# A change to a kernel

A Trainium2 kernel in Tile for eight cores. Each change is traced through the code before it is run; then its result is given, and at the end why.

## The inputs

From the reference program:

~~~python
D_MODEL = 1024
BATCH = 1
SEQ = 512
DEPTH = 2
GRID_W = 64
CTX_LEN = 256
HEAD_DIM = 64
ATTN_W = D_MODEL // 2
N_Q_HEADS = ATTN_W // HEAD_DIM
N_KV_HEADS = max(1, N_Q_HEADS // 4)
GQA_GROUP = N_Q_HEADS // N_KV_HEADS
KV_W = N_KV_HEADS * HEAD_DIM
ROPE_AXIS_DIM = HEAD_DIM // 2
ROPE_THETA = 10000.0
Q_BLOCK = 128
FOURIER_W = D_MODEL // 4
FOURIER_GROUPS = 4
FOURIER_GROUP_DIM = FOURIER_W // FOURIER_GROUPS
HYENA_W = D_MODEL - ATTN_W - FOURIER_W
HYENA_BANDS = 16
HYENA_EMB = 1 + 2 * HYENA_BANDS
HYENA_FILTER_W = 64
HYENA_FAST_DECAY = 0.3
HYENA_SLOW_DECAY = 1.5
HYENA_TARGET = 1e-2
MIX_W = ATTN_W + FOURIER_W + HYENA_W
Q0 = 0
K0 = ATTN_W
V0 = K0 + KV_W
F0 = V0 + KV_W
H0 = F0 + FOURIER_W
IN_W = H0 + 3 * HYENA_W
D_FF = int(math.ceil(8 * D_MODEL / 3 / 128)) * 128
NORM_EPS = 1e-6
kernel_name = 'hybrid_attn_fourier_hyena_dit'
~~~

The reference program's inputs, by name, type and shape, before any split over the cores:

~~~text
x: bfloat16 [1, 512, 1024]
c: bfloat16 [1, 1024]
ctx: bfloat16 [1, 256, 1024]
c_ctx: bfloat16 [1024]
w_mod: bfloat16 [2, 1024, 6144]
b_mod: bfloat16 [2, 6144]
g_pre_mix: bfloat16 [2, 1024]
g_post_mix: bfloat16 [2, 1024]
g_pre_ffn: bfloat16 [2, 1024]
g_post_ffn: bfloat16 [2, 1024]
w_in: bfloat16 [2, 1024, 1792]
g_q: bfloat16 [2, 64]
g_k: bfloat16 [2, 64]
w_fourier: bfloat16 [2, 256, 256]
w_hy_conv: bfloat16 [2, 3, 768]
b_hy_conv: bfloat16 [2, 768]
hy_w1: bfloat16 [2, 33, 64]
hy_b1: bfloat16 [2, 64]
hy_fr1: bfloat16 [2, 64]
hy_w2: bfloat16 [2, 64, 64]
hy_b2: bfloat16 [2, 64]
hy_fr2: bfloat16 [2, 64]
hy_w3: bfloat16 [2, 64, 512]
hy_bias: bfloat16 [2, 256]
w_out: bfloat16 [2, 1024, 1024]
w_up: bfloat16 [2, 1024, 5632]
w_ffn_conv: bfloat16 [2, 3, 5632]
b_ffn_conv: bfloat16 [2, 5632]
w_down: bfloat16 [2, 2816, 1024]
~~~

## The kernel

This version passes the check below. Parts that the changes do not touch are left out, as marked.

~~~python
import math
import ml_dtypes
import numpy as np
from concourse import bass, mybir
F32 = mybir.dt.float32
F16 = mybir.dt.float16
BF16 = mybir.dt.bfloat16
AF = mybir.ActivationFunctionType
OP = mybir.AluOpType
AX = mybir.AxisListType
GROUPS = [list(range(8))]
EPS = 1e-6
def input_shard_spec():
    return {}
def make_constants():
    L = 512
    n = np.arange(L, dtype=np.float64)
    fa = 2 * np.pi * np.outer(n, n + 0.5) / 1024.0
    fd = np.stack([np.cos(fa), -np.sin(fa)], axis=1).reshape(4, 128, 2, L).transpose(1, 0, 2, 3)
    odd = 2 * np.pi * np.outer(n + 0.5, n + 0.5) / 1024.0
    sc = np.stack([np.cos(odd), np.sin(odd)], axis=1)
    sc = sc.reshape(4, 128, 2, L).transpose(1, 0, 2, 3)
# ... lines 23 to 55 left out
    return dict(
# ... lines 57 to 62 left out
        fd=c(fd).astype(np.float16),
        ident=np.eye(128, dtype=f32).astype(ml_dtypes.bfloat16),
    )
def kernel(tc, ins, outs):
    nc = tc.nc
    out = outs[0]
    pid = nc.partition_id()
    const = {k: nc.inline_tensor(v, name="k_" + k) for k, v in make_constants().items()}
    ds = bass.ds
    V, S, P, T, D = nc.vector, nc.scalar, nc.gpsimd, nc.tensor, nc.sync
# ... lines 73 to 78 left out
    ):
        def mm(name, dtype=F32):
            return ps.tile([128, 512 if dtype == F32 else 1024], dtype, tag="mm", bufs=4, name=name)
        def big(name):
            return ps.tile([128, 1024], F32, tag="big", bufs=2, name=name)
        def warm(n):
            pw = mm("p_warm")
            for _ in range(n):
                T.matmul(pw[:], ones16[:], zeros[:], start=True, stop=True)
        def half(name):
            return ps.tile([128, 512], F32, tag="big", bufs=2, name=name)
        hold = [None]
        box = {}
        def after(token):
            hold[0] = token
        def behind(token, inst):
            if token is not None:
                tc.add_manual_dep(
                    inst.ins,
                    token.ins.name,
                    mybir.DependencyInfo(mybir.DependencyClass.Sync, mybir.DependencyReason.DATA),
                    reason="behind an arrival",
                )
        loaded = [None]
        def load(out, in_, eng=None):
            inst = (eng or D).dma_start(out=out, in_=in_)
            if hold[0] is not None:
                tc.add_manual_dep(
                    inst.ins,
                    hold[0].ins.name,
                    mybir.DependencyInfo(mybir.DependencyClass.Sync, mybir.DependencyReason.DATA),
                    reason="loads leave the queues to the exchange",
                )
            loaded[0] = inst
        def load_wmod(l, c0, c1, tag, bufs):
            w = wts.tile([128, 2048 if tag == "wf" else 8192], BF16, tag=tag, bufs=bufs, name="wmod")
            return w[:, 0 : c1 - c0], ins["w_mod"][l, ds(pid * 128, 128), c0:c1]
        def load_win(l):
            wa = wts.tile([128, 8, 256], BF16, tag="wa", bufs=1, name="wa")
            wh = wts.tile([128, 8, 96], BF16, tag="wh", bufs=1, name="wh")
            return wa, wh
        def start_win(l, w, part=(0, 1)):
            wa, wh = w
            src = ins["w_in"][l, :, :].rearrange("(k p) n -> p k n", p=128)
            if 0 in part:
                load(out=wa[:, :, 0:64], in_=src[:, :, ds(pid * 64, 64)])
                load(out=wa[:, :, 64:128], in_=src[:, :, ds((pid // 4) * 64 + 512, 64)])
                load(out=wa[:, :, 128:192], in_=src[:, :, ds((pid // 4) * 64 + 640, 64)])
                load(out=wa[:, :, 192:256], in_=src[:, :, ds((pid // 2) * 64 + 768, 64)])
            if 1 in part:
                for n in range(3):
                    load(out=wh[:, :, 32 * n : 32 * n + 32], in_=src[:, :, ds(pid * 32 + 1024 + 256 * n, 32)])
        idb = cst.tile([128, 128], BF16, name="idb")
        r0 = cst.tile([2, 128], BF16, name="r0")
        rm = cst.tile([96, 128], BF16, name="rm")
        ra = cst.tile([16, 128], BF16, name="ra")
        rb = cst.tile([48, 128], BF16, name="rb")
        rhy = cst.tile([4, 128], BF16, name="rhy")
        xob = act.tile([96, 1024], BF16, name="xob")
        wma, wma_src = load_wmod(0, 0, 2048, "wf", 1)
        first = cst.tile([1, 2], F32, name="first")
        P.memset(first[:], 0.0)
        startup = tc.manual_schedule(
            engines={
                mybir.EngineType.DVE,
                mybir.EngineType.Activation,
                mybir.EngineType.PE,
                mybir.EngineType.Pool,
            }
        )
        startup.__enter__()
        S.activation(first[:, 0:1], first[:, 1:2], AF.Silu)
        load(out=idb[:], in_=const["ident"][:, :], eng=S)
        load(out=r0[0:1, :], in_=ins["c"][0:1, ds(pid * 128, 128)], eng=S)
        load(out=r0[1:2, :], in_=ins["c_ctx"][ds(pid * 128, 128)].unsqueeze(0), eng=S)
        load(out=wma, in_=wma_src)
        load(out=xob[0:64, :], in_=ins["x"][0, ds(pid * 64, 64), :])
        load(out=xob[64:96, :], in_=ins["ctx"][0, ds(pid * 32, 32), :])
        zt = act.tile([66, 768], F16, name="zt", tag="sq", bufs=1)
        w1b = cst.tile([66, 2, 64], BF16, name="w1b")
        load(out=zt[:], in_=const["z"][:, :])
        for h in range(2):
            load(out=w1b[33 * h : 33 * h + 33], in_=ins["hy_w1"][:, :, :].rearrange("l e f -> e l f"))
        csl = cst.tile([128, 2], F16, name="csl")
        p = mm("p_r0", BF16)
        T.transpose(p[:, 0:2], r0[:], idb[0:2, 0:2])
        S.activation(csl[:], p[:, 0:2], AF.Silu)
        for n, name in enumerate(("hy_b1", "hy_fr1", "hy_b2", "hy_fr2")):
            load(out=rhy[n : n + 1, :], in_=ins[name][:, :].rearrange("l f -> (l f)").unsqueeze(0), eng=S)
        load(out=rm[:], in_=ins["b_mod"][:, :].rearrange("l (s p) -> (l s) p", p=128))
        load(out=ra[:], in_=ins["g_pre_mix"][:, :].rearrange("l (j p) -> (l j) p", p=128))
        w_in = [load_win(0), None]
        HY = 0
        w2d = cst.tile([128, 128], BF16, name="w2d")
        P.memset(w2d[:], 0.0)
        for l in range(2):
            load(out=w2d[64 * l : 64 * l + 64, 64 * l : 64 * l + 64], in_=ins["hy_w2"][l, :, :])
        start_win(0, w_in[0], (0,))
        w3b = cst.tile([128, 2, 32], BF16, name="w3b")
        dec = cst.tile([128, 6, 2, 32], F32, name="dec")
        hyb = cst.tile([128, 2, 32], BF16, name="hyb")
        sc = cst.tile([128, 4, 2, 512], F16, name="sc")
        rope = cst.tile([128, 2, 6, 64], F16, name="rope")
        gqk = cst.tile([128, 2, 2, 64], BF16, name="gqk")
        rh = cst.tile([8, 96], BF16, name="rh")
        cs = cst.tile([128, 4, 2, 512], F16, name="cs")
        fd = wts.tile([128, 4, 2, 512], F16, tag="wu", bufs=1, name="fd")
        ch = cst.tile([128, 32], F16, name="ch")
        rf = cst.tile([16, 352], BF16, name="rf")
        load(
            out=dec[:].rearrange("p t h c -> p (t h c)"),
            in_=const["dec"][ds(pid, 1), :, :, :, :].rearrange("o p t h c -> p (o t h c)"),
        )
        w3src = ins["hy_w3"][:, :, :].rearrange("l e f -> (l e) f")
        load(out=w3b[:, 0, :], in_=w3src[:, ds(pid * 32, 32)])
        load(out=w3b[:, 1, :], in_=w3src[:, ds(pid * 32 + 256, 32)])
        load(out=rope[:], in_=const["rope"][:, :, :, :])
        for q, name in enumerate(("g_q", "g_k")):
            load(out=gqk[:, :, q, :], in_=ins[name][:, :].partition_broadcast(128))
        load(out=rh[0:6, :].rearrange("a (g c) -> a g c", g=3), in_=ins["w_hy_conv"][:, :, :].rearrange("l t (g c) -> (l t) g c", g=3)[:, :, ds(pid * 32, 32)])
        load(out=rh[6:8, :].rearrange("a (g c) -> a g c", g=3), in_=ins["b_hy_conv"][:, :].rearrange("l (g c) -> l g c", g=3)[:, :, ds(pid * 32, 32)])
        ident = cst.tile([128, 128], F32, name="ident")
        V.tensor_copy(ident[:], idb[:])
        id16 = cst.tile([128, 128], F16, name="id16")
        V.tensor_copy(id16[:], idb[:])
        mhalf = cst.tile([128, 16], F32, name="mhalf")
        P.memset(mhalf[:], -0.5)
        ones16 = cst.tile([128, 128], F16, name="ones16")
        P.memset(ones16[:], 1.0)
        zeros = cst.tile([128, 512], F16, name="zeros")
        P.memset(zeros[:], 0.0)
        eps = cst.tile([128, 1], F32, name="eps")
        P.memset(eps[:], EPS)
        onesb = cst.tile([128, 128], BF16, name="onesb")
        P.memset(onesb[:], 1.0)
        ones32 = cst.tile([96, 128], F32, name="ones32")
        P.memset(ones32[:], 1.0)
        def modulate_start(parts, every, meanwhile=lambda: None):
            p, cols, mine = modulate_mm(parts)
            return modulate_send(parts, every, cols, mine, meanwhile)
        def modulate_mm(parts):
            p = mm("p_mod")
            cols = sum(w.shape[1] // 128 for _, _, w in parts)
            mine = cst.tile([128, 2 * cols], F32, name=f"mine{cols}")
# ... lines 223 to 231 left out
        def modulate_send(parts, every, cols, mine, meanwhile=lambda: None):
            ef = every[:, :, 0 : 2 * cols]
            with tc.collective(replica_groups=GROUPS, shared_outs=[ef], sems=1) as cc:
                (recv,) = cc.sems
                inc = cc.remote_dma_broadcast_einops(ef, mine[:], remote_sem=recv, repeat="R p f -> S p R f")
                meanwhile()
                box["token"] = cc.wait_inc(recv, inc, acquire=[ef])
            return parts, cols, ef
        def modulate_finish(state):
            parts, cols, ef = state
            res = cst.tile([128, cols, 2], F32, name=f"res{cols}")
            V.tensor_reduce(res[:].rearrange("p c v -> p (c v)"), ef.rearrange("p r f -> p f r"), AX.X, OP.add)
            c0 = 0
            where = {}
            for l, s0, w in parts:
                n = w.shape[1] // 128
                for k in range(n // 8):
                    where[l, s0 + k] = res[:, c0 + 8 * k : c0 + 8 * k + 8, :]
                b = rmc[:, 48 * l + 8 * s0 : 48 * l + 8 * s0 + n].unsqueeze(2).to_broadcast([128, n, 2])
                V.tensor_tensor(res[:, c0 : c0 + n, :], res[:, c0 : c0 + n, :], b, OP.add)
                c0 += n
            return where
        def pre_gain(mod, l, s_sh, gain):
            g = cst.tile([128, 8, 2], F32, name="gsc", tag="gsc", bufs=4)
            gb = gain.unsqueeze(2).to_broadcast([128, 8, 2])
            V.scalar_tensor_tensor(g[:], mod[l, s_sh + 1], 1.0, gb, OP.add, OP.mult)
            return g, mod[l, s_sh]
        def post_gain(mod, l, s, gain):
            g = cst.tile([128, 8, 2], F32, name="gpo", tag="gpo", bufs=4)
            V.tensor_tensor(g[:], mod[l, s], gain.unsqueeze(2).to_broadcast([128, 8, 2]), OP.mult)
            return g
        xc = act.tile([128, 8, 96], F32, name="xc")
        gt = act.tile([128, 3, 8, 96], F16, name="gt")
        P.memset(gt[96:128, 2, :, :], 0.0)
        ssx = cst.tile([128, 96], F32, name="ssx")
        def over_j(ap, nj=8):
            return ap.unsqueeze(1).to_broadcast([128, nj, ap.shape[-1]])
        def side(ap, v, w):
            return ap[:, :, v : v + 1].to_broadcast([128, ap.shape[1], w])
        def col_sum(p1, col, sq, ntk, js=range(8), first=True, last=True):
            for j in js:
                T.matmul(
                    p1[0:ntk, col : col + 1], sq[:, j, 0:ntk], onesb[:, 0:1], start=first and j == js[0], stop=last and j == js[-1]
                )
        def rsqrt(src, ntk, name):
            r = wrk.tile([96, 1], F32, name="r", tag=name)
            V.tensor_scalar(r[0:ntk], src, 1.0 / 1024, EPS, OP.mult, OP.add)
            P.tensor_tensor(r[0:ntk], r[0:ntk], mhalf[0:ntk, 0:1], OP.pow)
            return r
        def spread(r, ntk, name):
            dg = wrk.tile([96, 96], F32, name="dg", tag="dg", bufs=1)
            V.tensor_scalar_mul(dg[0:ntk, 0:ntk], ident[0:ntk, 0:ntk], r[0:ntk])
            p2 = mm(name)
            T.matmul(p2[:, 0:ntk], ones32[0:ntk, :], dg[0:ntk, 0:ntk], start=True, stop=True)
            return p2
        NJ = 6
        def exchange(ox, oc, meanwhile=lambda: None):
            hx = act.tile([128, 8, 512], F16, tag="hx", bufs=1, name="hx")
            hc = act.tile([128, 8, 256], F16, tag="hc", bufs=1, name="hc")
            sends = [(hx[:, 0:4], ox[:, 0:4]), (hx[:, 4:8], ox[:, 4:8])]
            if oc is not None:
                sends.append((hc[:], oc[:]))
            with tc.collective(replica_groups=GROUPS, shared_outs=[d for d, _ in sends], sems=len(sends)) as cc:
                incs = [
                    cc.remote_dma_broadcast_einops(
                        d.rearrange("p j (r t) -> p j r t", r=8), o, remote_sem=sem, repeat="R p j t -> S p j R t"
                    )
                    for (d, o), sem in zip(sends, cc.sems)
                ]
                meanwhile()
                for (d, _), sem, inc in zip(sends, cc.sems, incs):
                    box["token"] = cc.wait_inc(sem, inc, acquire=[d])
            return hx, hc
        def gained(pre, ntk):
            g = pre[0]
            xg = act.tile([128, 8, 96], F32, name="xg", tag="xg", bufs=1)
            P.tensor_tensor(xg[:, :, 0:64], xc[:, :, 0:64], side(g, 0, 64), OP.mult)
            if ntk == 96:
                P.tensor_tensor(xg[:, :, 64:96], xc[:, :, 64:96], side(g, 1, 32), OP.mult)
            return xg
        SPLIT = ((0, 5), (5, 8))
        def all_sum(p, sq, ntk, js=range(8), first=True, last=True):
            for j in js:
                T.matmul(p[:, 0:ntk], onesb[:], sq[:, j, 0:ntk], start=first and j == js[0], stop=last and j == js[-1])
        def norm_factor(src, ntk, name):
            r = wrk.tile([128, 96], F32, name="r", tag=name, bufs=1)
            S.activation(r[:, 0:ntk], src, AF.Abs_reciprocal_sqrt, bias=eps[:], scale=1.0 / 1024)
            return r
        def advance(halves, ga, pre, ntk, xg=None, dst=None, table=AF.Silu, meanwhile=lambda: None):
            with tc.manual_schedule(
                engines={mybir.EngineType.DVE, mybir.EngineType.Pool, mybir.EngineType.Activation, mybir.EngineType.PE}
            ):
                return advance_body(halves, ga, pre, ntk, xg, dst, table, meanwhile)
        def advance_body(halves, ga, pre, ntk, xg, dst, table, meanwhile):
            sq = act.tile([128, 8, 96], BF16, name="sqn", tag="sqn")
            m2 = act.tile([128, 8, 96], BF16, name="m2n", tag="m2", bufs=1)
            xm = act.tile([128, 8, 96], BF16, name="xmn", tag="qn", bufs=1)
            m = act.tile([128, 8, 96], F32, name="mres", tag="mres")
            p1 = mm("p_st")
            for a, (j0, j1) in enumerate(SPLIT):
                pv = halves[a][:, 0 : (j1 - j0) * ntk].rearrange("p (j t) -> p j t", t=ntk)
                js = slice(j0, j1)
                S.activation(sq[:, js, 0:ntk], pv, AF.Square)
                all_sum(p1, sq, ntk, range(j0, j1), a == 0, a == 1)
                V.tensor_tensor(m[:, js, 0:64], pv[:, :, 0:64], side(ga[:, js], 0, 64), OP.mult)
                if ntk == 96:
                    V.tensor_tensor(m[:, js, 64:96], pv[:, :, 64:96], side(ga[:, js], 1, 32), OP.mult)
            if dst is not None:
                r1 = norm_factor(p1[:, 0:ntk], ntk, "rs1")
                for js in (slice(0, 4), slice(4, 8)):
                    V.tensor_tensor(m[:, js, 0:64], m[:, js, 0:64], over_j(r1[:, 0:64], 4), OP.mult)
                    V.tensor_tensor(dst[:, js], xc[:, js, 0:64], m[:, js, 0:64], OP.add)
                return None
            p2 = mm("p_st2")
            p3 = mm("p_st3")
            for a, (j0, j1) in enumerate(SPLIT):
                js = slice(j0, j1)
                S.activation(m2[:, js, 0:ntk], m[:, js, 0:ntk], AF.Square)
                if a == 0:
                    r1 = norm_factor(p1[:, 0:ntk], ntk, "rs1")
                V.scalar_tensor_tensor(xm[:, js, 0:ntk], xc[:, js, 0:ntk], 2.0, m[:, js, 0:ntk], OP.mult, OP.mult)
                all_sum(p2, m2, ntk, range(j0, j1), a == 0, a == 1)
                all_sum(p3, xm, ntk, range(j0, j1), a == 0, a == 1)
            g, sh = pre
            vj, pj = slice(0, NJ), slice(NJ, 8)
            mg = act.tile([128, 8, 96], F32, name="mg", tag="m1", bufs=1)
            u = mg[:, pj, 0:64]
            q = mg[:, vj, 0:64]
            P.tensor_tensor(u, m[:, pj, 0:64], side(g[:, pj], 0, 64), OP.mult)
            V.tensor_tensor(q, m[:, vj, 0:64], side(g[:, vj], 0, 64), OP.mult)
            t = wrk.tile([128, 96], F32, name="t", tag="tss", bufs=1)
            V.tensor_tensor(t[:, 0:ntk], p2[:, 0:ntk], r1[:, 0:ntk], OP.mult)
            V.tensor_tensor(t[:, 0:ntk], p3[:, 0:ntk], t[:, 0:ntk], OP.add)
            V.tensor_tensor(t[:, 0:ntk], t[:, 0:ntk], r1[:, 0:ntk], OP.mult)
            V.tensor_tensor(ssx[:, 0:ntk], t[:, 0:ntk], ssx[:, 0:ntk], OP.add)
            r2 = norm_factor(ssx[:, 0:ntk], ntk, "rs2")
            P.tensor_tensor(u, u, over_j(r1[:, 0:64], 8 - NJ), OP.mult)
            P.tensor_tensor(u, u, xg[:, pj, 0:64], OP.add)
            V.tensor_tensor(q, q, over_j(r1[:, 0:64], NJ), OP.mult)
            V.tensor_tensor(q, q, xg[:, vj, 0:64], OP.add)
            warm(22)
            ox = act.tile([128, 8, 64], F16, name="ox", tag="ox", bufs=1)
            P.tensor_tensor(u, u, over_j(r2[:, 0:64], 8 - NJ), OP.mult)
            P.tensor_tensor(ox[:, pj], u, side(sh[:, pj], 0, 64), OP.add)
            for js in (slice(0, 4), slice(4, NJ)):
                q = mg[:, js, 0:64]
                V.tensor_tensor(q, q, over_j(r2[:, 0:64], js.stop - js.start), OP.mult)
                V.tensor_tensor(ox[:, js], q, side(sh[:, js], 0, 64), OP.add)
            oc = None
            if ntk == 96:
                oc = act.tile([128, 8, 32], F16, name="oc", tag="oc", bufs=1)
                q = mg[:, :, 64:96]
                V.tensor_tensor(q, m[:, :, 64:96], side(g, 1, 32), OP.mult)
                V.tensor_tensor(q, q, over_j(r1[:, 64:96]), OP.mult)
                V.tensor_tensor(q, q, xg[:, :, 64:96], OP.add)
                V.tensor_tensor(q, q, over_j(r2[:, 64:96]), OP.mult)
                V.tensor_tensor(oc[:], q, side(sh, 1, 32), OP.add)
            hx, hc = exchange(ox, oc)
            meanwhile()
            if table is not None:
                touch = cst.tile([1, 1], F32, name="touch", tag="touch", bufs=1)
                S.activation(touch[:], r2[0:1, 0:1], table)
            V.tensor_tensor(m[:, :, 0:ntk], m[:, :, 0:ntk], over_j(r1[:, 0:ntk]), OP.mult)
            V.tensor_tensor(xc[:, :, 0:ntk], xc[:, :, 0:ntk], m[:, :, 0:ntk], OP.add)
            return hx, hc
        def filter_hidden():
            rcb = cst.tile([128, 4], F32, name="rcy")
            p = mm("p_rhy", BF16)
            T.transpose(p[:, 0:4], rhy[:], idb[0:4, 0:4])
            V.tensor_copy(rcb[:], p[:, 0:4])
            fsc = cst.tile([128, 2], F32, name="fsc")
            V.tensor_scalar_mul(fsc[:, 0:1], rcb[:, HY + 1 : HY + 2], 1.0 / (2 * math.pi))
            V.tensor_scalar_mul(fsc[:, 1:2], rcb[:, HY + 3 : HY + 4], 1.0 / (2 * math.pi))
            magic = 12582912.0
            fsb = cst.tile([128, 2], F32, name="fsb")
            for stage in range(2):
                V.tensor_tensor(
                    fsb[:, stage : stage + 1], fsc[:, stage : stage + 1], rcb[:, HY + 2 * stage : HY + 1 + 2 * stage], OP.mult
                )
            h1 = act.tile([128, 768], F16, name="h1", tag="qn", bufs=1)
            h2 = wrk.tile([128, 768], F16, name="h2", tag="pr")
            w1s = w1b[:].rearrange("e l f -> e (l f)")
            pairs = ((w1s, zt, h1), (w2d[:], h1, h2))
            def hidden_stage(stage):
                w, src, dst = pairs[stage]
                pa = big("p_f")
                for lo, hi in ((0, 512), (512, 768)):
                    T.matmul(pa[:, lo:hi], w, src[:, lo:hi], start=True, stop=True)
                t = act.tile([128, 768], F32, name="ft", tag="m1", bufs=1)
                k = act.tile([128, 768], F32, name="fk", tag="m2", bufs=1)
                S.activation(
                    t[:], pa[:, 0:768], AF.Identity, bias=fsb[:, stage : stage + 1], scale=fsc[:, stage : stage + 1]
                )
                def last(eng=V):
                    eng.tensor_scalar(k[:], t[:], magic, magic, OP.add, OP.subtract)
                    eng.tensor_tensor(t[:], t[:], k[:], OP.subtract)
                    S.activation(dst[:], t[:], AF.Sin, scale=6.283185)
                return last
            return h2, hidden_stage
        def filter_taps(h2):
            pm = wrk.tile([128, 4, 3, 2, 32], F16, name="pm", tag="ptt")
            snorm = cst.tile([128, 3, 32], F32, name="snorm")
            abs_ = []
            def case_taps(case):
# ... lines 436 to 445 left out
                hd = wrk.tile([128, 4, 2, 32], F32, name="hd", tag="hd", bufs=3)
# ... lines 447 to 452 left out
                ab = wrk.tile([128, 4, 2, 32], F16, name="ab", tag="ab", bufs=3)
# ... lines 454 to 458 left out
        def filter_norms(taps):
            pm, snorm, abs_ = taps
            pn = mm("p_n")
            for case, (ab, nt) in enumerate(abs_):
                for t in range(2 * nt):
                    T.matmul(
# ... lines 465 to 472 left out
        def filter_spectra(pm):
            kr = cst.tile([128, 4, 3, 32], F32, name="kr")
            ki = cst.tile([128, 4, 3, 32], F32, name="ki")
            pfs = []
            for q in range(2):
                pf = mm("p_fd")
                for j in range(4):
                    for t in range(4):
                        na = 3 if t < 2 else 2
                        T.matmul(
                            pf[:, 96 * j : 96 * j + 32 * na],
                            fd[:, t, q, 128 * j : 128 * j + 128],
                            pm[:, t, 0:na, q, :],
                            start=t == 0,
                            stop=t == 3,
                        )
                pfs.append(pf)
            return kr, ki, pfs
        def spectra_scaled(snorm, kr, ki, pfs):
            sb = snorm[:].rearrange("p a c -> p (a c)").unsqueeze(1).to_broadcast([128, 4, 96])
            for k, pf in zip((kr, ki), pfs):
                V.tensor_tensor(
                    k[:].rearrange("p j a c -> p j (a c)"), pf[:, 0:384].rearrange("p (j f) -> p j f", j=4), sb, OP.mult
                )
            hyb32 = cst.tile([128, 2, 32], F32, name="hyb32")
            P.tensor_scalar(hyb32[:], hyb[:], 1.0 / 32.0, None, OP.mult)
            for case, l in enumerate((0, 1, 0)):
                P.tensor_tensor(
                    kr[:, :, case, :], kr[:, :, case, :], hyb32[:, l, :].unsqueeze(1).to_broadcast([128, 4, 32]), OP.add
                )
        def rope_tables(l, token=None):
            cg = cst.tile([128, 6, 2, 64], F32, name="cg", tag="cg", bufs=1)
            sg = cst.tile([128, 6, 2, 64], F32, name="sg", tag="sg", bufs=1)
            for q in range(2):
                g = gqk[:, l, q, :]
                behind(token, P.tensor_tensor(cg[:, :, q, :], rope[:, 0], g.unsqueeze(1).to_broadcast([128, 6, 64]), OP.mult))
                gh = g.rearrange("p (a h d) -> p a h d", a=2, h=2)
                so = sg[:, :, q, :].rearrange("p t (a h d) -> p t a h d", a=2, h=2)
                si = rope[:, 1].rearrange("p t (a h d) -> p t a h d", a=2, h=2)
                for h in range(2):
                    behind(token, P.tensor_tensor(
                        so[:, :, :, h, :],
                        si[:, :, :, h, :],
                        gh[:, :, 1 - h, :].unsqueeze(1).to_broadcast([128, 6, 2, 16]),
                        OP.mult,
                    ))
            return cg, sg
        pxt = mm("p_xt", BF16)
        for j in range(8):
            T.transpose(pxt[:, 96 * j : 96 * j + 96], xob[:, 128 * j : 128 * j + 128], idb[0:96, 0:96])
        every = act.tile([128, 8, 96], F32, name="everya", tag="gr", bufs=1)
        sq0 = act.tile([128, 8, 96], BF16, name="sqn", tag="sqn")
        ssq0 = cst.tile([96, 1], F32, name="ssq0")
        junk = act.tile([96, 1024], F16, name="junk", tag="m2", bufs=1)
        S.activation(junk[:], xob[:], AF.Square, accum_out=ssq0[:])
        rmc = cst.tile([128, 96], F32, name="rmc")
        rca = cst.tile([128, 16], F32, name="rca")
        xg = act.tile([128, 8, 96], F32, name="xg", tag="xg", bufs=1)
        def first_norm():
            r1 = rsqrt(ssq0[:], 96, "r1")
            box["h2"], hidden_stage = filter_hidden()
            V.tensor_copy(xc[:].rearrange("p j t -> p (j t)"), pxt[:, 0:768])
            box["r0"] = spread(r1, 96, "p_rb0")
            turn = hidden_stage(0)
            p = mm("p_rm", BF16)
            T.transpose(p[:, 0:96], rm[:], idb[0:96, 0:96])
            V.tensor_copy(rmc[:], p[:, 0:96])
            p = mm("p_ra", BF16)
            T.transpose(p[:, 0:16], ra[:], idb[0:16, 0:16])
            V.tensor_copy(rca[:], p[:, 0:16])
            V.tensor_tensor(xg[:], xc[:], over_j(box["r0"][:, 0:96]), OP.mult)
            turn(P)
            box["last"] = hidden_stage(1)
        mod = modulate_finish(modulate_start([(0, 0, wma)], every, first_norm))
        r = box["r0"]
        g0, sh0 = pre_gain(mod, 0, 0, rca[:, 0:8])
        ox = act.tile([128, 8, 64], F16, name="ox", tag="ox", bufs=1)
        oc = act.tile([128, 8, 32], F16, name="oc", tag="oc", bufs=1)
        for v, lo, hi, o, js in (
            (0, 0, 64, ox, slice(0, 4)),
            (0, 0, 64, ox, slice(4, 8)),
            (1, 64, 96, oc, slice(0, 8)),
        ):
            if v == 1:
                box["last"]()
            q = xg[:, js, lo:hi]
            V.tensor_tensor(q, q, side(g0[:, js], v, hi - lo), OP.mult)
            V.tensor_tensor(o[:, js], q, side(sh0[:, js], v, hi - lo), OP.add)
        hx, hc = exchange(ox, oc, lambda: box.update(rope=rope_tables(0)))
        cg, sg = box["rope"]
        S.activation(sq0[:], xc[:], AF.Square)
        p2 = mm("p_st")
        all_sum(p2, sq0, 96)
        S.copy(ssx[:], p2[:, 0:96])
        warm(8)
        taps, case_taps = filter_taps(box["h2"])
        for case in range(3):
            case_taps(case)
        box["taps"] = taps
        touch = cst.tile([1, 1], F32, name="touch", tag="touch", bufs=1)
        S.activation(touch[:], taps[2][2][0][0:1, 0, 0, 0:1], AF.Abs_reciprocal_sqrt)
        startup.__exit__(None, None, None)
        def load_wout(l):
            wo = wts.tile([128, 8, 1024], BF16, tag="wo", bufs=1, name="wo")
            wf = wts.tile([128, 2, 1024], BF16, tag="wf", bufs=1, name="wf")
            return wo, wf
        def start_wf(l, w):
            wo, wf = w
            load(out=wf[:], in_=ins["w_out"][l, 512:768, :].rearrange("(t p) n -> p t n", p=128))
        def start_wout(l, w):
            wo, wf = w
            load(out=wo[0:64, :, :], in_=ins["w_out"][l, 0:512, :].rearrange("(s p) n -> p s n", p=64))
            load(out=wo[96:128, :, 0:256], in_=ins["w_fourier"][l, :, :].rearrange("(r k) n -> k r n", k=32))
            load(out=wo[64:96, :, :], in_=ins["w_out"][l, 768:1024, :].rearrange("(s p) n -> p s n", p=32))
        def load_wup(l):
            return wts.tile([128, 8, 2, 352], BF16, tag="wu", bufs=1, name="wu")
        def start_wup(l, wu):
            src = ins["w_up"][l, :, :].rearrange("(k p) n -> p k n", p=128)
            for gv in range(2):
                load(out=wu[:, :, gv, :], in_=src[:, :, ds(pid * 352 + gv * 2816, 352)])
        def load_wdown(l, i):
            m = 128 if i < 2 else 96
            wd = wts.tile([128, 8, 1024], BF16, tag="wd", bufs=3, name="wd")
            rows = ins["w_down"][l, :, :].rearrange("(r q) n -> q r n", q=352)
            load(out=wd[0:m, :, :], in_=rows[128 * i : 128 * i + m, :, :])
            return wd
        after(box["token"])
        start_win(0, w_in[0], (1,))
        load(out=ch[:], in_=const["ch"][ds(pid % 2, 1), :, :].rearrange("o p c -> p (o c)"))
        load(out=hyb[:], in_=ins["hy_bias"][:, ds(pid * 32, 32)].partition_broadcast(128))
        w_out = [load_wout(0), None]
        load(out=fd[:], in_=const["fd"][:, :, :, :])
        load(out=sc[:], in_=const["sc"][:, :, :, :])
        start_wf(0, w_out[0])
        load(out=cs[:], in_=const["cs"][:, :, :, :])
        wmb, wmb_src = load_wmod(0, 2048, 6144, "wd", 3)
        load(out=wmb, in_=wmb_src)
        for n, name in enumerate(("g_post_mix", "g_pre_ffn", "g_post_ffn")):
            load(out=rb[16 * n : 16 * n + 16, :], in_=ins[name][:, :].rearrange("l (j p) -> (l j) p", p=128))
        for gv in range(2):
# ... lines 613 to 620 left out
        def alltoall(dst, src):
            with tc.collective(replica_groups=GROUPS, shared_outs=[dst], sems=1) as cc:
                (recv,) = cc.sems
                inc = cc.remote_dma_broadcast_einops(dst, src, remote_sem=recv, rearrange="R p S f -> S p R f")
                box["token"] = cc.wait_inc(recv, inc, acquire=[dst])
        def mixer(*args):
            with tc.manual_schedule(
                engines={mybir.EngineType.PE, mybir.EngineType.DVE, mybir.EngineType.Activation, mybir.EngineType.Pool}
            ):
                return mixer_body(*args)
        def mixer_body(l, hx, hc, cg, sg):
# ... lines 632 to 634 left out
            mix = act.tile([128, 8, ntk], F16, name="mix", tag="mix", bufs=1)
            def tok(t, j):
                if t < 4:
                    return hx[:, j, 128 * t : 128 * t + 128]
                return hc[:, j, 128 * (t - 4) : 128 * (t - 3)]
            vf = act.tile([128, 6, 128], F16, name="vf", tag="vf", bufs=1)
            qk = act.tile([128, 6, 2, 64], F16, name="qk", tag="qk", bufs=1)
            live = {}
            def project(b):
# ... lines 644 to 660 left out
                sq = wrk.tile([128, 2, nq, 64], F32, name="sq", tag="sqq")
                S.activation(sq[:], pv[:, :, c0:128].rearrange("p u (q d) -> p u q d", d=64), AF.Square)
                S.copy(vf[:, bs, 0 : c1 - 128], pv[:, :, 128:c1])
                ssq = wrk.tile([128, 2 * nq], F32, name="ssq", tag="ssq")
                V.tensor_reduce(ssq[:], sq[:].rearrange("p t q d -> p (t q) d"), AX.X, OP.add)
                S.activation(ssq[:], ssq[:], AF.Abs_reciprocal_sqrt, bias=eps[:], scale=1.0 / 64)
                live[b] = ssq, q0, nq, pv
            def rotate(b):
# ... lines 669 to 671 left out
                m1 = wrk.tile([128, 2, nq, 64], F32, name="m1", tag="m1q")
                m2 = wrk.tile([128, 2, nq, 64], F32, name="m2", tag="m2q")
# ... lines 674 to 681 left out
            def scale(b):
                ssq, q0, nq, m1 = live.pop(b)
                V.tensor_tensor(
                    qk[:, 2 * b : 2 * b + 2, q0:2, :],
                    m1[:],
                    ssq[:].rearrange("p (t q) -> p t q", q=nq).unsqueeze(3).to_broadcast([128, 2, nq, 64]),
                    OP.mult,
                )
            cx = act.tile([96, 512], F32, name="cx", tag="cx", bufs=1)
            cc_ = act.tile([96, 256], F32, name="cc_", tag="cc_", bufs=1)
            u16 = act.tile([32, 768], F16, name="u16", tag="u16", bufs=1)
            phs = {}
            HW = ((cx, 512, 0, hx), (cc_, 256, 512, hc))
            def hyena_in(w):
                dst, n, off, src = HW[w]
                ph = mm("p_h")
                for j in range(8):
                    T.matmul(ph[0:96, 0:n], wh[:, j, :], src[:, j, :], start=j == 0, stop=j == 7)
                phs[w] = ph
                S.activation(dst[:], ph[0:96, 0:n], AF.Identity, bias=hw[3], scale=hw[1])
            def hyena_conv(w, part):
                dst, n, off, src = HW[w]
                pt = phs[w][0:96, 0:n]
                if part == 0:
                    V.scalar_tensor_tensor(dst[:, 1:n], pt[:, 0 : n - 1], hw[0], dst[:, 1:n], OP.mult, OP.add)
                else:
                    V.scalar_tensor_tensor(dst[:, 0 : n - 1], pt[:, 1:n], hw[2], dst[:, 0 : n - 1], OP.mult, OP.add)
            def hyena_gate(w):
                dst, n, off, src = HW[w]
                V.tensor_tensor(u16[:, off : off + n], dst[32:64, :], dst[64:96, :], OP.mult)
            qkt = act.tile([64, 2, 768], F16, name="qkt", tag="qkt", bufs=1)
            def heads_x():
                for q in (1, 0):
                    pt = mm("p_qkt", F16)
                    for t in range(4):
                        T.transpose(pt[0:64, 128 * t : 128 * t + 128], qk[:, t, q, :], id16[:])
                    if q == 1:
                        V.tensor_copy(qkt[:, q, 0:512], pt[0:64, 0:512])
                    else:
                        S.copy(qkt[:, q, 0:512], pt[0:64, 0:512])
            def heads_ctx():
                pt = mm("p_qkc", F16)
                q0 = l
                for q in range(q0, 2):
                    for t in range(2):
                        T.transpose(pt[0:64, 256 * q + 128 * t : 256 * q + 128 * t + 128], qk[:, 4 + t, q, :], id16[:])
                V.tensor_copy(
                    qkt[:, q0:2, 512:768], pt[0:64, 256 * q0 : 512].rearrange("p (q t) -> p q t", t=256)
                )
            o16 = act.tile([128, 6, 64], F16, name="o16", tag="o16", bufs=1)
            def scores(t):
# ... lines 733 to 740 left out
                mx = wrk.tile([128, 1], F32, name="mx", tag="mx", bufs=3)
                V.reduce_max(mx[:], pss[:, 0:wid], axis=AX.X)
                V.tensor_scalar_mul(mx[:], mx[:], -0.125)
                pr = wrk.tile([128, 768], F16, name="pr", tag="pr")
                sm = wrk.tile([128, 1], F32, name="sm", tag="sm", bufs=3)
                S.activation(pr[:, 0:wid], pss[:, 0:wid], AF.Exp, bias=mx[:], scale=0.125, accum_out=sm[:])
                live[t] = pr, sm
            def flip(t, eng):
                pr, sm = live[t]
                n = 6 if t < 4 else 2
                ppt = mm("p_pt", F16)
                for i in range(n):
                    T.transpose(ppt[:, 128 * i : 128 * i + 128], pr[:, 128 * i : 128 * i + 128], id16[:])
                ptt = wrk.tile([128, 768], F16, name="ptt", tag="ptt")
                if eng is V:
                    V.tensor_copy(ptt[:, 0 : 128 * n], ppt[:, 0 : 128 * n])
                else:
                    S.copy(ptt[:, 0 : 128 * n], ppt[:, 0 : 128 * n])
                live[t] = ptt, sm
            def weigh(t):
                ptt, sm = live.pop(t)
                chunks = range(6) if t < 4 else range(4, 6)
                V.reciprocal(sm[:], sm[:])
                po = mm("p_o")
                for n, c in enumerate(chunks):
                    T.matmul(
                        po[:, 0:64], ptt[:, 128 * n : 128 * n + 128], vf[:, c, 0:64], start=n == 0, stop=n == len(chunks) - 1
                    )
                V.tensor_scalar_mul(o16[:, t, :], po[:, 0:64], sm[:])
            def attn_out(w):
                t0, ntl = ((0, 4), (4, 2))[w]
                lo, hi = ((0, 64), (64, 96))[w]
                pt = mm("p_ot", F16)
                for t in range(ntl):
                    T.transpose(pt[0:64, 128 * t : 128 * t + 128], o16[:, t0 + t, :], id16[:])
                V.tensor_copy(mix[0:64, :, lo:hi], pt[0:64, 0 : 128 * ntl].rearrange("p (r t) -> p r t", r=8))
            ut = act.tile([128, 4, 2, 32], F16, name="ut", tag="ut", bufs=1)
            def hyena_turn():
                pu = mm("p_ut", F16)
                for t in range(6 if l == 0 else 4):
                    T.transpose(pu[:, 32 * t : 32 * t + 32], u16[:, 128 * t : 128 * t + 128], id16[0:32, 0:32])
                V.tensor_copy(ut[:, :, 0, :], pu[:, 0:128].rearrange("p (t c) -> p t c", c=32))
                if l == 0:
                    V.tensor_copy(ut[:, 0:2, 1, :], pu[:, 128:192].rearrange("p (t c) -> p t c", c=32))
# ... lines 785 to 799 left out
            def hyena_middle(pd):
                kr, ki, _ = box["spectra"]
                ab = act.tile([128, 4, 2, 2, 32], F16, name="yab", tag="yab", bufs=1)
                t1 = act.tile([128, 4, 2, 2, 32], F32, name="t1", tag="m1", bufs=1)
                t2 = act.tile([128, 4, 2, 2, 32], F32, name="t2", tag="m2", bufs=1)
                pdv = pd[:].rearrange("p (j q w c) -> p j q w c", j=4, q=2, w=2)
                for w in range(nw):
                    case = (l, 2)[w]
                    V.tensor_tensor(
                        t1[:, :, :, w, :],
                        pdv[:, :, :, w, :],
                        kr[:, :, case, :].unsqueeze(2).to_broadcast([128, 4, 2, 32]),
                        OP.mult,
                    )
# ... lines 814 to 817 left out
            def hyena_back(ab, w):
                n = (512, 256)[w]
                py = mm("p_y")
                for j in range(4):
                    for q in range(2):
# ... lines 823 to 828 left out
                        )
                dst = (cx, cc_)[w]
                lo, hi = ((0, 64), (64, 96))[w]
                V.scalar_tensor_tensor(
                    mix[64:96, :, lo:hi],
                    py[64:96, 0:n].rearrange("p (r t) -> p r t", r=8),
                    1.0 / 16.0,
# ... lines 836 to 839 left out
            gg = act.tile([128, 768], F16, name="gg", tag="gg", bufs=1)
            def fourier_in(w):
                n = (512, 256)[w]
                t0, ntl = ((0, 4), (4, 2))[w]
                pg = mm("p_g")
                for q in range(2):
                    for t in range(ntl):
                        rhs = cs[:, t, q, :] if w == 0 else cs[:, t, q, 0:512:2]
                        T.matmul(pg[64 * q : 64 * q + 64, 0:n], vf[:, t0 + t, 64:128], rhs, start=t == 0, stop=t == ntl - 1)
                S.activation(gg[:, 512 * w : 512 * w + n], pg[:, 0:n], AF.Copy, scale=1.0 / math.sqrt(n))
            def fourier_out(w):
                n = (512, 256)[w]
                pq = mm("p_fy")
                T.matmul(pq[96:128, 0:n], ch[:], gg[:, 512 * w : 512 * w + n], start=True, stop=True)
                lo, hi = ((0, 64), (64, 96))[w]
                S.copy(mix[96:128, :, lo:hi], pq[96:128, 0:n].rearrange("p (r t) -> p r t", r=8))
            touch = cst.tile([1, 1], F32, name="touch", tag="touch", bufs=1)
            if l == 0:
                project(0)
                rotate(0)
                rch = cst.tile([96, 8], F32, name="rch")
                p = mm("p_rh", BF16)
                T.transpose(p[0:96, 0:8], rh[:], idb[0:8, 0:8])
                V.tensor_copy(rch[:], p[0:96, 0:8])
                box["rch"] = rch
# ... lines 865 to 963 left out
            rec = act.tile([128, 8, ntk], F16, name="mixr", tag="mixr", bufs=1)
# ... lines 965 to 968 left out
            else:
                box["xg"] = gained(box[1][2], 64)
            warm(9)
            wo, wf = w_out[l]
# ... lines 973 to 982 left out
            ff = act.tile([128, 2, ntk], F16, name="ff", tag="u16", bufs=1)
            S.copy(ff[:].rearrange("p t n -> p (t n)"), pf[:, 0 : 2 * ntk])
            pb = [half("p_mix"), half("p_mix")]
            for a, (j0, j1) in enumerate(SPLIT):
                for j in range(j0, j1):
                    for r in range(8):
# ... lines 989 to 1005 left out
        def ffn(*args):
            with tc.manual_schedule(
                engines={mybir.EngineType.PE, mybir.EngineType.DVE, mybir.EngineType.Activation, mybir.EngineType.Pool}
            ):
                return ffn_body(*args)
        def ffn_body(l, hx, hc, fill):
# ... lines 1012 to 1014 left out
            rec = act.tile([128, 3, 8, ntk], F16, name="gr", tag="gr", bufs=1)
            pb = [half("p_dn"), half("p_dn")]
            def up(i):
                m = 128 if i < 2 else 96
                for n, lo, hi, src in ((512, 0, 64, hx), (256, 64, 96, hc))[: 2 if l == 0 else 1]:
                    cv = []
                    pus = [mm("p_u"), mm("p_u")]
                    for j0, j1 in ((0, 4), (4, 8)) if i == 0 and lo == 0 else ((0, 8),):
                        for gv in range(2):
                            for j in range(j0, j1):
# ... lines 1025 to 1031 left out
                    for gv in range(2):
                        c = act.tile([128, 512], F32, name="fc", tag=("qn", "m1", "m2", "sq")[fcn[0] % 4], bufs=1)
# ... lines 1034 to 1053 left out
                    V.tensor_tensor(
                        gt[0:m, i, :, lo:hi],
                        cv[0][0:m, 0:n].rearrange("p (r t) -> p r t", r=8),
                        cv[1][0:m, 0:n].rearrange("p (r t) -> p r t", r=8),
# ... lines 1058 to 1084 left out
            touch = cst.tile([1, 1], F32, name="touch", tag="touch", bufs=1)
# ... lines 1086 to 1089 left out
        def fill_mod():
            p = mm("p_rb_", BF16)
            T.transpose(p[:, 0:48], rb[:], idb[0:48, 0:48])
            rcb = cst.tile([128, 48], F32, name="rcb")
            V.tensor_copy(rcb[:], p[:, 0:48])
            box["rcb"] = rcb
            every = act.tile([128, 8, 96], F32, name="everyb", tag="sq", bufs=1)
            box["mod"] = modulate_start([(0, 2, wmb)], every)
        def fill_gains():
            rcb = box["rcb"]
            mod = modulate_finish(box["mod"])
            box[0] = [
                None,
                post_gain(mod, 0, 2, rcb[:, 0:8]),
                pre_gain(mod, 0, 3, rcb[:, 16:24]),
                post_gain(mod, 0, 5, rcb[:, 32:40]),
            ]
            box["xg"] = gained(box[0][2], 96)
        def fill_conv():
            p = mm("p_rf", BF16)
            rcf = cst.tile([128, 3, 16], F32, name="rcf")
            for i in range(3):
                m = 128 if i < 2 else 96
                T.transpose(p[0:m, 16 * i : 16 * i + 16], rf[:, 128 * i : 128 * i + m], idb[0:16, 0:16])
            for i in range(3):
                m = 128 if i < 2 else 96
                V.tensor_copy(rcf[0:m, i, :], p[0:m, 16 * i : 16 * i + 16])
            box["rcf"] = rcf
# ... lines 1118 to 1122 left out
        wo1 = wts.tile([128, 8, 1024], BF16, tag="wo", bufs=1, name="wmod1")
        wmb = wo1[:].rearrange("p a b -> p (a b)")[:, 0:6144]
        load(out=wmb, in_=ins["w_mod"][1, ds(pid * 128, 128), :])
        def mod_products():
            box["p_mod"] = modulate_mm([(1, 0, wmb)])
        hx, hc = advance(pb, box[0][1], box[0][2], 96, box["xg"], meanwhile=mod_products)
        cg, sg = box["rope"]
        def fill_mod1(step):
            if step == 0:
                every = act.tile([128, 8, 96], F32, name="every1", tag="mres")
# ... lines 1133 to 1142 left out
            ]
            box["xg"] = gained(box[1][0], 96)
        pb = ffn(0, hx, hc, fill_mod1)
        after(box["token"])
# ... lines 1147 to 1149 left out
        start_win(1, w_in[1])
        hx, hc = advance(pb, box[0][3], box[1][0], 96, box["xg"], table=None)
        after(box["token"])
        start_wout(1, w_out[1])
# ... lines 1154 to 1158 left out
        w_down[1].append(load_wdown(1, 1))
        hx, hc = advance(pb, box[1][1], box[1][2], 64, box["xg"])
        after(box["token"])
        w_down[1].append(load_wdown(1, 2))
        pb = ffn(1, hx, hc, lambda step: None)
        yt = act.tile([128, 8, 64], BF16, name="yt")
        advance(pb, box[1][3], None, 64, dst=yt)
        yb = act.tile([64, 1024], BF16, name="yb", tag="xob")
        py = mm("p_out", BF16)
        yall = wts.tile([64, 2, 8, 512], BF16, tag="wo", bufs=1, name="yall")
        for a in range(2):
            for j in range(4 * a, 4 * a + 4):
                T.transpose(py[0:64, 128 * j : 128 * j + 128], yt[:, j, :], idb[:])
            (V.tensor_copy if a else S.copy)(yb[:, 512 * a : 512 * a + 512], py[0:64, 512 * a : 512 * a + 512])
        parts = [yall[:, a] for a in range(2)]
        with tc.collective(replica_groups=GROUPS, shared_outs=parts, sems=2) as cc:
# ... lines 1175 to 1185 left out
~~~

## The check

Each version is built for the chip and then run in the instruction-level simulator with its race detector on. The run must end, and the outputs must be finite and agree with the reference within bounds. A version can fail by a data race, a semaphore race, a deadlock, NaN or inf, wrong values, a read of memory that it has not written, or a refusal by the build. The simulator fills memory that was never written with NaN and refuses most reads of bytes that still belong to an earlier tile. Tile gives a tile its slot at its first write; tiles of one tag take their slots in the order in which the code first writes them, while other ready work may be reordered; a deadlock over slots is found when the kernel is built.

## Change 1, to the kernel above

~~~diff
--- before.py
+++ after.py
@@ -148,12 +148,14 @@
         )
         startup.__enter__()
         S.activation(first[:, 0:1], first[:, 1:2], AF.Silu)
-        load(out=idb[:], in_=const["ident"][:, :], eng=S)
+        load(out=idb[:], in_=const["ident"][:, :])
         load(out=r0[0:1, :], in_=ins["c"][0:1, ds(pid * 128, 128)], eng=S)
         load(out=r0[1:2, :], in_=ins["c_ctx"][ds(pid * 128, 128)].unsqueeze(0), eng=S)
         load(out=wma, in_=wma_src)
         load(out=xob[0:64, :], in_=ins["x"][0, ds(pid * 64, 64), :])
         load(out=xob[64:96, :], in_=ins["ctx"][0, ds(pid * 32, 32), :])
+        for n, name in enumerate(("hy_b1", "hy_fr1", "hy_b2", "hy_fr2")):
+            load(out=rhy[n : n + 1, :], in_=ins[name][:, :].rearrange("l f -> (l f)").unsqueeze(0))
         zt = act.tile([66, 768], F16, name="zt", tag="sq", bufs=1)
         w1b = cst.tile([66, 2, 64], BF16, name="w1b")
         load(out=zt[:], in_=const["z"][:, :])
@@ -163,8 +165,6 @@
         p = mm("p_r0", BF16)
         T.transpose(p[:, 0:2], r0[:], idb[0:2, 0:2])
         S.activation(csl[:], p[:, 0:2], AF.Silu)
-        for n, name in enumerate(("hy_b1", "hy_fr1", "hy_b2", "hy_fr2")):
-            load(out=rhy[n : n + 1, :], in_=ins[name][:, :].rearrange("l f -> (l f)").unsqueeze(0), eng=S)
         load(out=rm[:], in_=ins["b_mod"][:, :].rearrange("l (s p) -> (l s) p", p=128))
         load(out=ra[:], in_=ins["g_pre_mix"][:, :].rearrange("l (j p) -> (l j) p", p=128))
         w_in = [load_win(0), None]
@@ -517,31 +517,31 @@
                         OP.mult,
                     ))
             return cg, sg
-        pxt = mm("p_xt", BF16)
-        for j in range(8):
-            T.transpose(pxt[:, 96 * j : 96 * j + 96], xob[:, 128 * j : 128 * j + 128], idb[0:96, 0:96])
         every = act.tile([128, 8, 96], F32, name="everya", tag="gr", bufs=1)
         sq0 = act.tile([128, 8, 96], BF16, name="sqn", tag="sqn")
         ssq0 = cst.tile([96, 1], F32, name="ssq0")
         junk = act.tile([96, 1024], F16, name="junk", tag="m2", bufs=1)
-        S.activation(junk[:], xob[:], AF.Square, accum_out=ssq0[:])
         rmc = cst.tile([128, 96], F32, name="rmc")
         rca = cst.tile([128, 16], F32, name="rca")
         xg = act.tile([128, 8, 96], F32, name="xg", tag="xg", bufs=1)
         def first_norm():
+            pxt = mm("p_xt", BF16)
+            for j in range(8):
+                T.transpose(pxt[:, 96 * j : 96 * j + 96], xob[:, 128 * j : 128 * j + 128], idb[0:96, 0:96])
+            S.activation(junk[:], xob[:], AF.Square, accum_out=ssq0[:])
             r1 = rsqrt(ssq0[:], 96, "r1")
             box["h2"], hidden_stage = filter_hidden()
             V.tensor_copy(xc[:].rearrange("p j t -> p (j t)"), pxt[:, 0:768])
             box["r0"] = spread(r1, 96, "p_rb0")
             turn = hidden_stage(0)
+            turn()
             p = mm("p_rm", BF16)
             T.transpose(p[:, 0:96], rm[:], idb[0:96, 0:96])
             V.tensor_copy(rmc[:], p[:, 0:96])
             p = mm("p_ra", BF16)
             T.transpose(p[:, 0:16], ra[:], idb[0:16, 0:16])
             V.tensor_copy(rca[:], p[:, 0:16])
-            V.tensor_tensor(xg[:], xc[:], over_j(box["r0"][:, 0:96]), OP.mult)
-            turn(P)
+            P.tensor_tensor(xg[:], xc[:], over_j(box["r0"][:, 0:96]), OP.mult)
             box["last"] = hidden_stage(1)
         mod = modulate_finish(modulate_start([(0, 0, wma)], every, first_norm))
         r = box["r0"]
~~~

### Trace

1. The diff in order.
 - Hunk 1: the load of `idb` moves from the `S` queue to the default `D` queue. The four `rhy` row loads move from `S`, after the `csl` activation, to `D`, after the `xob` loads. Buffers: `idb` [128,128] BF16, `rhy` [4,128] BF16.
 - Hunk 2a: the `p_xt` tile (tag `mm`, bufs=4) with its eight transposes, and the Square of `xob` into `junk` (tag `m2`) and `ssq0`, move from before `modulate_start` into `first_norm`.
 - Hunk 2b: `turn(P)` at the end becomes `turn()` right after `hidden_stage(0)`, so the range reduction runs on `V`.
 - Hunk 2c: the product into `xg` moves from `V` to `P`. Its operands are `xg`, `xc` and `box["r0"]`.

2. The `idb` load. Readers are `T.transpose(p[:, 0:2], r0[:], idb[0:2, 0:2])`, later transposes, and the copies into `ident` and `id16`. Does any of them lose its wait when the queue changes? Tile derives waits from tile accesses, so each reader waits for this DMA whichever queue issues it. The write is traced before every reader. No reader loses its wait.

3. The `rhy` loads. In `load`, `hold[0]` is still `None` here, because `after` is first called after `startup.__exit__`, so no manual edge is added. The rows are n = 0, 1, 2, 3, with source `l f` flattened: 2·64 = 128 elements into [1,128]. The sole printed reader is `T.transpose(p[:, 0:4], rhy[:], idb[0:4, 0:4])` in `filter_hidden`, traced later. All four rows are written before it, and `rhy` was allocated above as a `cst` tile under that name. `D` is not among the engines held by `manual_schedule`, and the loads wait on nothing from the moved code. Nothing circular is formed.

4. Order of tag `mm`. Before the change: `p_r0`, `p_xt`, `p_mod`, `p_rhy`, `p_rb0`, `p_rm`, `p_ra`. After it: `p_r0`, `p_mod`, `p_xt`, `p_rhy`, `p_rb0`, `p_rm`, `p_ra`. With four slots: `p_r0` 0, `p_mod` 1, `p_xt` 2, `p_rhy` 3; `p_rb0`, `p_rm` and `p_ra` then need slots that earlier tiles have freed.
 - Slot 0 frees after `S.activation(csl[:], p[:, 0:2], AF.Silu)`, earlier on `S`.
 - Slot 1 frees after the product is copied to `mine`. That copy is in the unprinted part of `modulate_mm`, which runs whole before `modulate_send` calls `meanwhile()`.
 - Slot 2 frees after `V.tensor_copy(xc[:]...)`, traced before `spread`, hence before `p_ra`.
 Could the in-order engines block on this? The slot-2 release stands on `V` ahead of the `dg` product, and the `p_ra` transpose stands on `T` behind `p_rb0`. Every release precedes its claimant on each queue involved, so no cycle appears.

5. The moved Square. `ssq0` is written by `S.activation(junk[:], xob[:], ...)`, now the first ScalarE work in `first_norm`, and `rsqrt(ssq0[:], 96, "r1")` follows it. `junk` claims tag `m2`; the next `m2` tile is `fk`, first written in `turn()`, after `junk`. `xob` is loaded before. `junk` keeps its one writer, so the tag sequence `junk`, `fk`, `fk` holds.

6. `pxt` is now a local of `first_norm`. Its readers: `V.tensor_copy(..., pxt[:, 0:768])` is in the same function, and no printed line outside it uses `pxt`. The transposes cover 8·96 = 768 columns of the 1024 BF16 columns in one 2 KiB bank, and exactly 768 are read. Name and extent agree.

7. `turn()` moved up and onto `V`. `hidden_stage(0)` writes `t` by `S.activation` from `pa`, with `fsb` and `fsc` written earlier on `V`. `turn()` then writes `k` and updates `t` on `V`, and `S` writes `h1` by Sin. `V` waits for `S`, which waits for the `T` matmuls of `w1s` and `zt`; on `T` these stand behind the `p_rb0` matmul, whose operand `dg` is already ahead on `V`. Does `V` block something `S` needs? The next `V` items are the `rmc` and `rca` copies, not inputs of the Identity activation. `hidden_stage(1)` reads `h1` and claims the second `ft` on `m1`, after the Sin has released the first. This also closes.

8. The `xg` product. New line: `P.tensor_tensor(xg[:], xc[:], over_j(box["r0"][:, 0:96]), OP.mult)`. Who holds each operand?
 - `xg`: `act` tile [128,8,96] F32. It has a single writer here and no tag conflict before it.
 - `xc`: `act` tile, written by the `V` copy above.
 - `box["r0"]`: set by `box["r0"] = spread(r1, 96, "p_rb0")`. In `spread`: `p2 = mm(name)`, `T.matmul(p2[:, 0:ntk], ones32[...], dg[...], ...)`, `return p2`. And `mm` returns `ps.tile([128, 512 ...], ..., tag="mm", bufs=4)`.

9. Is `p2` a PSUM tile? It is the output of a matmul, and TensorE can write only to PSUM, so `ps` is a PSUM pool. `spread` makes no SBUF copy, and `over_j` only unsqueezes and broadcasts the access pattern. The broadcast factor therefore still sits in PSUM when `P`, which is `nc.gpsimd`, takes it as its second input. On the old line `V` read it, which VectorE may do with one PSUM input.

10. Is the operand legal for `P`? The Trainium skill's page on PSUM says GpSimd cannot touch PSUM at all, and that a GpSimd operation with a PSUM operand fails the verifier. Other `P` lines fit this limit: `P.tensor_tensor(u, u, over_j(r1[:, 0:64], 8 - NJ), OP.mult)` uses `r1` from `norm_factor`, a `wrk` tile, and the old `turn(P)` used `k` and `t` from `act`. The call names the engine explicitly, so Tile has no engine choice to redirect it. The instruction is emitted unconditionally when `first_norm` runs, once, as it stands.

11. Remaining consumer: `xg` is read afterwards by `V.tensor_tensor(q, q, side(g0[:, js], v, hi - lo), OP.mult)`, with the cross-engine wait from Tile. The ordering there would be sound, but it does not matter beside step 10.

12. Weighing. The queue moves, the tag order, the moved Square and the earlier `turn()` each close. The one fault is certain on every schedule and met while the kernel is being built: a GpSimd instruction with the PSUM tile `p_rb0` as operand. The forecast is a refusal by the build, before any simulated race or value could be seen.

Verdict before the run: the build refuses it (chance of passing: 3 in 100).

### Result

The version was refused by the build.

~~~text
ValueError: I-274 (InstTensorTensor): ins[1], tensor 'p_rb0_257', is in PSUM, which the Pool engine (nc.gpsimd) cannot read or write, and the compiler refuses it. Issue this instruction on nc.vector or nc.scalar, or give it a tensor in SBUF
~~~

## Trying a fix

Steps 8 to 10 found this fault: `ins[1]`, tensor `p_rb0_257`, is `box["r0"]`, the PSUM tile that `spread` returns. A repair that leaves the product on Pool must give `P` an SBUF factor. `S.copy` into a `wrk` tile does so and leaves the product on Pool. No other printed `P` line reads PSUM.

~~~diff
--- before.py
+++ after.py
@@ -534,4 +534,6 @@
             V.tensor_copy(xc[:].rearrange("p j t -> p (j t)"), pxt[:, 0:768])
             box["r0"] = spread(r1, 96, "p_rb0")
+            r0s = wrk.tile([128, 96], F32, name="r0s", tag="tss", bufs=1)
+            S.copy(r0s[:], box["r0"][:, 0:96])
             turn = hidden_stage(0)
             turn()
@@ -542,5 +544,5 @@
             T.transpose(p[:, 0:16], ra[:], idb[0:16, 0:16])
             V.tensor_copy(rca[:], p[:, 0:16])
-            P.tensor_tensor(xg[:], xc[:], over_j(box["r0"][:, 0:96]), OP.mult)
+            P.tensor_tensor(xg[:], xc[:], over_j(r0s[:]), OP.mult)
             box["last"] = hidden_stage(1)
         mod = modulate_finish(modulate_start([(0, 0, wma)], every, first_norm))
~~~

ScalarE may read PSUM, and the Pool product then has only SBUF operands. The copy waits for the `p_rb0` matmul, behind which the stage 0 matmuls already stand, so no cycle forms. Tag `tss` already holds a [128, 96] F32 tile in `advance_body`, written much later, so no space is added. What remains is a fault in the moved loads or in the `mm` order that the refusal hid, which looks unlikely. Chance of passing: 88 in 100.

The patched version passed the check.

The run confirms that with the factor in SBUF the Pool product builds and the whole version passes; it was not run on a chip. The patch cures the fault and gives up no part of the change. It costs one more ScalarE instruction, ahead of the stage 0 Identity activation. The copy could perhaps also stand just before the product, behind the Identity and the Sin; that placing was not run. No run tested the moved loads or the early `turn()` alone.

## Why change 1 failed

The deciding rule, that GpSimd cannot touch PSUM, is the Trainium skill's, on its page about PSUM; the build's message states it too. Broadcasting an access pattern moves no data, so `over_j` cannot lift this limit. In the passing kernel the same product stood on `V.tensor_tensor(xg[:], xc[:], ...)`, where VectorE may take one PSUM input.

The trace in hindsight. The forecast was right. Step 9 decided it by following the factor to its pool, and step 10 by setting that against the engine `P`; both hold.

Step 4 leans on an unprinted line: the copy of `p_mod` into `mine` inside `modulate_mm`. The refusal does not test steps 2 to 7, since no program was made. The patched version keeps the queue moves, the moved Square, the early `turn()` and the `mm` sequence of step 4, so its check accepts those together. In that sequence one point differs: the read that frees the slot of `p_rb0` is now the ScalarE copy and not the `xg` product.

To carry over. When an instruction is put on GpSimd, trace every operand, the output included, back through the helpers and broadcasts to the pool that allocated it, and check that none is a PSUM tile.
